# A change to a kernel

A Trainium2 kernel in raw Bass. Each change is traced through the code before it is run; then its result is given, and at the end why.

## The inputs

From the reference program:

~~~python
D_MODEL = 1024
BATCH = 1
SEQ = 2048
DEPTH = 1
DEC_BATCH = 1
DEC_SEQ = 32
PAST_LEN = 1024
CHUNK = 64
MIX_WIDTH = D_MODEL
D_POOL = MIX_WIDTH // 2
POOL_WINDOWS = (2, 4, 8, 16)
POOL_GROUPS = len(POOL_WINDOWS)
POOL_GC = D_POOL // POOL_GROUPS
POOL_HIST = max(POOL_WINDOWS) - 1
D_ATTN = MIX_WIDTH - D_POOL
HEAD_DIM = 64
N_HEADS = D_ATTN // HEAD_DIM
N_KV_HEADS = 2
KV_GROUP = N_HEADS // N_KV_HEADS
N_IDX_HEADS = 8
D_IDX = 32
TOPK_MAX = 256
Q_BLOCK = 128
NUM_BUCKETS = 32
MAX_DISTANCE = 1024
EPS = 1e-6
ATTN_SCALE = HEAD_DIM ** -0.5
INDEX_SCALE = (D_IDX ** -0.5) * (N_IDX_HEADS ** -0.5)
_IN_SIZES = (D_POOL, D_POOL, N_HEADS * HEAD_DIM, N_KV_HEADS * HEAD_DIM, N_KV_HEADS * HEAD_DIM,
             N_IDX_HEADS * D_IDX, D_IDX, N_IDX_HEADS, D_ATTN)
IN_COLS = sum(_IN_SIZES)
_SPLITS = tuple(int(s) for s in np.cumsum(_IN_SIZES)[:-1])
kernel_name = "hybrid_pool_dsa_streaming_step"
_drawn_inputs = setup_inputs
def setup_inputs(seed: int = 0) -> dict:
    key = jax.random.key(seed)
    ks = jax.random.split(key, 16)
    f32 = jnp.float32
    return {
        "x_prompt": jax.random.normal(ks[0], (BATCH, SEQ, D_MODEL), f32),
        "x_sample": jax.random.normal(ks[1], (DEC_BATCH, DEC_SEQ, D_MODEL), f32),
        "cache_k": jax.random.normal(ks[2], (DEPTH, DEC_BATCH, PAST_LEN, N_KV_HEADS, HEAD_DIM), f32),
        "cache_v": jax.random.normal(ks[3], (DEPTH, DEC_BATCH, PAST_LEN, N_KV_HEADS, HEAD_DIM), f32),
        "cache_kidx": jax.random.normal(ks[4], (DEPTH, DEC_BATCH, PAST_LEN, D_IDX), f32),
        "state_pool": jax.random.normal(ks[5], (DEPTH, DEC_BATCH, POOL_HIST, D_POOL), f32),
        "rel_bias": 0.5 * jax.random.normal(ks[6], (NUM_BUCKETS, N_HEADS), f32),
        "g_pre": 1.0 + 0.01 * jax.random.normal(ks[7], (DEPTH, D_MODEL), f32),
        "w_in": jax.random.normal(ks[8], (DEPTH, D_MODEL, IN_COLS), f32) * D_MODEL ** -0.5,
        "w_pool": jax.random.normal(ks[9], (DEPTH, POOL_GROUPS, POOL_GC, POOL_GC), f32) * POOL_GC ** -0.5,
        "pool_scale": 1.0 + 0.01 * jax.random.normal(ks[10], (DEPTH, D_POOL), f32),
        "w_out": jax.random.normal(ks[11], (DEPTH, MIX_WIDTH, D_MODEL), f32) * MIX_WIDTH ** -0.5,
        "g_post": 1.0 + 0.01 * jax.random.normal(ks[12], (DEPTH, D_MODEL), f32),
    }
def setup_inputs(seed=0):
    import zlib
    import numpy as np
    out = dict(_drawn_inputs(seed))
    spreads = {}
    factors = {}
    for name, (base, spread) in spreads.items():
        noise = np.random.default_rng([zlib.crc32(name.encode()), seed]).standard_normal(out[name].shape)
        drawn = base * np.exp(spread * noise) if base else spread * noise
        out[name] = __import__('jax').numpy.asarray(drawn.astype(out[name].dtype))
    for name, factor in factors.items():
        out[name] = (out[name] * factor).astype(out[name].dtype)
    return out
~~~

## The kernel

This version passes the check below. Parts that the changes do not touch are left out, as marked.

~~~python
from contextlib import ExitStack
import numpy as np
import concourse.bass as bass
from concourse import mybir
ALU = mybir.AluOpType
ACT = mybir.ActivationFunctionType
AX = mybir.AxisListType
F32 = mybir.dt.float32
F32R = mybir.dt.float32r
BF16 = mybir.dt.bfloat16
F16 = mybir.dt.float16
I32 = mybir.dt.int32
U32 = mybir.dt.uint32
P = 128
D = 1024
DC = D // P
SEQ, DEC, PAST = 2048, 32, 1024
CHUNK = 64
NPT = SEQ // P
ST = NPT
NT = NPT + 1
TOKENS = NT * P
DPOOL, NG = 512, 4
HIST = 15
UOFF = 16
NH, HD, NKV, GRP = 8, 64, 2, 4
NIH, DI = 8, 32
TOPK = 256
NBUCKETS = 32
EPS = 1e-6
ATTN_SCALE = HD ** -0.5
INDEX_SCALE = (DI ** -0.5) * (NIH ** -0.5)
C_U, C_GA, C_Q, C_K, C_V, C_QI, C_KI, C_WI, C_GB = 0, 512, 1024, 1536, 1664, 1792, 2048, 2080, 2088
COLS = 2600
BASE = {"GB": C_GB, "Q": C_Q, "GA": C_GA, "U": C_U}
FIRST_ORDER = [(kind, g) for g in range(4) for kind in ("GB", "Q", "GA", "U")]
LAST_ORDER = [(kind, g) for g in range(4) for kind in ("U", "GA")] + [(kind, g) for g in range(4) for kind in ("GB", "Q")]
GROUP = DC * P
TMW = C_GB - C_K
BIAS_TILES = 6
BIAS_W = BIAS_TILES * P
GLEN = BIAS_W + P - 1
MASKED = -1e30
UNSEEN = -2.0
LEAST = -3e38
ZOOM_AT = 16
ALL_ROUNDS = 26
EXPONENT = 0x7F800000
INVERSE = float(254 << 23)
MAGIC = float(0x5F3759DF)
EARLY = range(TOPK // P, 6)
SEARCH_PIECES = [(r, r + 2) for r in range(0, ALL_ROUNDS, 2)]
BLOCKS = [(0, 4), (4, 4), (8, 4), (12, 2), (14, 3)]
SHARES = {4: [4, 4, 4, 4], 2: [8, 8], 3: [3, 3, 10]}
def key_tiles(t):
    return t + 1 if t < NPT else PAST // P + 1
def place_of(t):
    return t if t < NPT else PAST // P
def score_chunks(t):
    n = key_tiles(t) * P
    return [(a, min(a + 1024, n)) for a in range(0, n, 1024)]
# ... lines 62 to 64 left out
    def scale(n):
        while unscaled and n:
            steps.append(("WG", *unscaled.pop(0)))
            n -= 1
# ... lines 69 to 71 left out
    def spread(k):
        for _ in range(min(k, len(pending))):
            steps.append(pending.pop(0))
    def project(step, left):
        k = -(-len(pending) // left) if left > 0 else 0
        pieces = [pending.pop(0) for _ in range(min(k, len(pending), 2 * DC if step[0] == "TM" else DC))]
        aside = [short.pop(0) for _ in range(min(len(short), 2))]
        for i, piece in enumerate(aside):
            pieces.insert((i + 1) * (len(pieces) + len(aside) - i) // (len(aside) + 1) if pieces else i, piece)
        inside[step] = pieces
        steps.extend(pieces)
        steps.append(step)
    def seek():
        if seeking:
            steps.append(seeking.pop(0))
            if steps[-1][0] == "SM" and seeking:
                steps.append(seeking.pop(0))
    windows, short = [], []
    def pool_part():
        while windows:
            steps.append(("PD", *windows[0]))
            short.append(("PL", *windows.pop(0)))
    def transposes(t):
        short.extend(("TR", t, part) for part in range(3))
    def settle():
        while short:
            steps.append(short.pop(0))
    def scores(t):
        return [("I", t, h, c) for c in range(len(score_chunks(t))) for h in range(NIH)] if t >= TOPK // P else []
# ... lines 101 to 103 left out
        todo = [(k, b, g) for k, g in (LAST_ORDER if last else FIRST_ORDER)]
# ... lines 105 to 167 left out
def number(steps):
    fa, fg, fd, fi = {}, {}, {}, {}
    for s in steps:
        k = s[0]
        if k == "H":
            fa["H", s[1], 0] = len(fa)
            fa["H", s[1], 1] = len(fa)
        elif k == "TM":
            fa["TM", s[1], 0] = len(fa)
            fa["TM", s[1], 1] = len(fa)
        elif k in ("Q", "U"):
            fa[s] = len(fa)
        elif k in ("GB", "GA"):
            fg[s] = len(fg)
        elif k in ("TR", "PL", "CK", "HIST", "NP"):
            fd[s] = len(fd)
        elif k == "I":
            fi[s] = len(fi)
    return fa, fg, fd, fi
def build(nc, A):
    ctx = ExitStack()
    with ctx:
        keep = {}
        def sb(stack, name, shape, dt):
            return stack.enter_context(nc.sbuf_tensor(name, shape, dt))
        def sem(name):
            return ctx.enter_context(nc.semaphore(name))
        def dram(name, shape, dt=F32):
            return nc.dram_tensor(name, shape, dt, kind="Internal").ap()
        q_dram = [dram(f"q_{part}_scratch", (P, NT, GRP, P)) for part in ("high", "low")]
        gb_dram = dram("gb_scratch", (P, GRP, TOKENS))
        ma_dram = dram("ma_scratch", (P, NG, TOKENS))
        s_dram = dram("s_scratch", (NT, P, SEQ))
        m_dram = dram("mask_scratch", (EARLY[-1] + 1, P, SEQ), BF16)
        g_dram = dram("bias_scratch", (NH, P, GLEN))
        k_dram = dram("sample_keys_scratch", (NKV, P, PAST + P))
        identf = sb(ctx, "identf", [P, P], F32)
        identb = sb(ctx, "identb", [P, P], BF16)
        onesb = sb(ctx, "onesb", [P, P], BF16)
        k2 = [sb(ctx, f"k2_{kv}", [P, SEQ], F32R) for kv in range(NKV)]
        home = sb(ctx, "home", [P, 16 * GROUP + DC * TMW], F32)
        loaded = {name: ctx.enter_context(nc.semaphore(name)) for name in ("eb_in", "v_in", "S_in0")}
        xs_at = nc.sbuf_base
        xs = sb(ctx, "xs", [P, 3, D], F32)
        first_q = [nc.alloc_sbuf_tensor_at(f"first_q{i}", [P, NKV, GRP, P], F32R, offset=xs_at + 4 * D * i)
                   for i in range(3)]
        loaded |= {name: ctx.enter_context(nc.semaphore(name)) for name in ("qh_in0", "qh_in1", "ql_in0")}
        unit = sb(ctx, "unit", [P, NT], F32)
        banks = [ctx.enter_context(nc.psum_tensor(f"bank{i}", [P, 512], F32)) for i in range(4)]
        wide = [ctx.enter_context(nc.psum_tensor(f"wide{i}", [P, 1024], F32)) for i in range(2)]
        phase1(nc, A, sb, sem, identf, identb, onesb, k2, home, loaded, unit, xs, first_q, banks, wide, q_dram, gb_dram,
               ma_dram, s_dram, m_dram, g_dram, k_dram)
        phase2(nc, A, sb, sem, identf, identb, onesb, k2, home, loaded, unit, xs, first_q, banks, wide, q_dram, gb_dram,
               ma_dram, s_dram, m_dram, g_dram, k_dram)
def inverse_root(dve, done, n, ms, y, tmp, ss, scale):
    dve.tensor_scalar(ms, ss, scale, EPS, ALU.mult, ALU.add).then_inc(done, 1)
    n += 1
    dve.wait_ge(done, n)
    dve.tensor_scalar(y.bitcast(I32), ms.bitcast(I32), -0.5, MAGIC, ALU.mult, ALU.add).then_inc(done, 1)
    n += 1
    for _ in range(3):
        dve.wait_ge(done, n)
        dve.tensor_tensor(tmp, y, ms, ALU.mult).then_inc(done, 1)
        n += 1
        dve.wait_ge(done, n)
        dve.scalar_tensor_tensor(tmp, tmp, -0.5, y, ALU.mult, ALU.mult).then_inc(done, 1)
        n += 1
        dve.wait_ge(done, n)
        dve.scalar_tensor_tensor(y, tmp, 1.5, y, ALU.add, ALU.mult).then_inc(done, 1)
        n += 1
    dve.wait_ge(done, n)
    return n
class Search:
    def __init__(self, sb, st, tiles, keys):
        self.above = sb(st, f"above{keys}", [P, keys], BF16)
        self.reach = sb(st, f"reach{keys}", [P, keys], BF16)
        self.cand, self.cnt, self.side, self.room, self.lo, self.hi = (
            sb(st, f"search{keys}_{i}", [P, tiles], F32) for i in range(6))
def half_width(r):
    return 2.0 ** -r
def normalise(dve, done, n, B, scores, units):
    for s, unit in zip(scores, units):
        dve.tensor_scalar(s, s, unit, None, ALU.mult).then_inc(done, 1)
    dve.memset(B.cand[:, 0:len(scores)], 0.0).then_inc(done, 1)
    return n + len(scores) + 1
def recentre(dve, done, n, B, scores):
    m = len(scores)
    dve.wait_ge(done, n)
    for i, s in enumerate(scores):
        dve.tensor_scalar(s, s, B.cand[:, i:i + 1], None, ALU.subtract).then_inc(done, 1)
    dve.wait_ge(done, n + m)
    dve.memset(B.cand[:, 0:m], 0.0).then_inc(done, 1)
    return n + m + 1
# ... lines 261 to 278 left out
def choose(dve, done, n, B, i, s):
    def link(ins):
        nonlocal n
        ins.then_inc(done, 1)
        n += 1
    half = half_width(ALL_ROUNDS - 1)
    col = slice(i, i + 1)
    w = s.shape[1]
    dve.wait_ge(done, n)
    link(dve.tensor_scalar(B.lo[:, col], B.cand[:, col], half, None, ALU.subtract))
    link(dve.tensor_scalar(B.hi[:, col], B.cand[:, col], half, None, ALU.add))
    dve.wait_ge(done, n)
    link(dve.tensor_scalar(B.above[:, 0:w], s, B.hi[:, col], None, ALU.is_gt, ALU.add, accum_out=B.cnt[:, col]))
    link(dve.tensor_scalar(B.reach[:, 0:w], s, B.lo[:, col], None, ALU.is_ge))
    dve.wait_ge(done, n)
    link(dve.tensor_scalar(B.room[:, col], B.cnt[:, col], -1.0, float(TOPK), ALU.mult, ALU.add))
    link(dve.tensor_tensor_scan(s, B.reach[:, 0:w], B.above[:, 0:w], 0.0, ALU.add, ALU.subtract))
    link(dve.tensor_tensor(B.above[:, 0:w], B.reach[:, 0:w], B.above[:, 0:w], ALU.add))
    dve.wait_ge(done, n)
    link(dve.scalar_tensor_tensor(B.reach[:, 0:w], s, B.room[:, col], B.above[:, 0:w],
                                  ALU.is_gt, ALU.is_ge))
    dve.wait_ge(done, n)
    return n
def homes(home):
    EB = home[:, 0:6 * GROUP].rearrange("p (h n) -> p h n", h=NH)
    S0 = home[:, 6 * GROUP:8 * GROUP]
    wout = home[:, 8 * GROUP:16 * GROUP].rearrange("p (c n) -> p c n", c=DC)
    vx = home[:, 16 * GROUP:16 * GROUP + NPT * 3 * HD].rearrange("p (j a d) -> p j a d", j=NPT, a=3)
    ma = home[:, 16 * GROUP + NPT * 3 * HD:16 * GROUP + NPT * 3 * HD + 2 * NG * P]\
        .rearrange("p (i g n) -> p i g n", i=2, g=NG)
    return EB, S0, wout, vx, ma
def load_q_tile(sp, out, part, t, came):
    both = part[:, t].rearrange("(k d) j n -> d k (j n)", k=NKV)
    for half in range(2):
        sp.dma_start(out[half * HD:(half + 1) * HD].rearrange("p k j n -> p k (j n)"), both).then_inc(came, 16)
def phase1(nc, A, sb, sem, identf, identb, onesb, k2, home, loaded, unit, xs, first_q, banks, wide, q_dram, gb_dram, ma_dram,
           s_dram, m_dram, g_dram, k_dram):
    steps, inside = phase1_steps()
    in_projection = {piece for pieces in inside.values() for piece in pieces}
    fa, fg, fd, fi = number(steps)
    norm_order = {s[1]: i for i, s in enumerate(x for x in steps if x[0] == "N")}
    pool_order = {s[1:]: i for i, s in enumerate(x for x in steps if x[0] == "PL")}
    with ExitStack() as st:
        WT = home[:, 16 * GROUP:16 * GROUP + DC * TMW].rearrange("p (c n) -> p c n", c=DC)
        WG = {part: home[:, i * GROUP:(i + 1) * GROUP].rearrange("p (c n) -> p c n", c=DC)
# ... lines 324 to 344 left out
        S = sb(st, "S", [P, 2, 1024], F32)
# ... lines 346 to 349 left out
        U = sb(st, "U", [P, NG, UOFF + 512], F32)
        win = sb(st, "win", [P, 2, UOFF + 512], F32)
        B = Search(sb, st, 1, key_tiles(EARLY[-1]) * P)
# ... lines 353 to 356 left out
        G = sb(st, "G", [NH, GLEN], F32)
# ... lines 358 to 405 left out
        def width(b):
            return BLOCKS[b][1] * P if b < len(BLOCKS) - 1 else 2 * P + DEC
        def span(b):
            return width(b) if b < len(BLOCKS) - 1 else 2 * P + UOFF + DEC
        def place_in_block(t):
            return P * (t - max(t0 for t0, _ in BLOCKS if t0 <= t))
        def index_keys(t):
            return kiT if t < NPT else kiTs
        chunk_order = {(t, c): i for i, (t, c) in enumerate(
            (t, c) for t in range(TOPK // P, NT) for c in range(len(score_chunks(t))))}
        def chunks_to(t):
            return sum(len(score_chunks(u)) for u in range(TOPK // P, t + 1))
        def stores_of(i, n):
            return 16 * len(range(i, n, 2))
        with nc.Block() as block:
            @block.sync
            def _(sp):
                def load_x(i, t):
                    if i >= 3:
                        prev = [u for u in norm_order if norm_order[u] == i - 3][0]
                        sp.wait_ge(fa_full, fa["H", prev, 1] + 1)
                    if t == ST:
                        sp.wait_ge(x_zeroed, 1)
                        sp.dma_start(xs[0:DEC, i % 3, :], A["x_sample"][0]).then_inc(x_in[i % 3], 16)
                    else:
                        sp.dma_start(xs[:, i % 3, :], A["x_prompt"][0, t * P:(t + 1) * P, :]).then_inc(x_in[i % 3], 16)
# ... lines 432 to 461 left out
                def load_ck(j):
                    if j >= 2:
                        sp.wait_ge(ck_split, j - 1)
                    sp.dma_start(ck[:, j % 2, :], A["cache_k"][0, 0, j * P:(j + 1) * P].rearrange("t k d -> t (k d)"))\
                      .then_inc(ck_in[j % 2], 16)
                load_ck(0)
                load_ck(1)
                def store_keys(j):
                    sp.wait_ge(kst_full, j + 1)
                    sp.dma_start(k_dram[:, :, j * P:(j + 1) * P].rearrange("k p n -> p k n"), kst[:, j % 2])\
                      .then_inc(ks_out[j % 2], 16)
# ... lines 473 to 587 left out
            def _(pool):
# ... lines 589 to 598 left out
                for s in steps:
# ... lines 600 to 604 left out
                    elif s[0] == "PD":
                        b, g = s[1:]
                        w = 2 << g
                        T = span(b)
# ... lines 609 to 652 left out
            def _(act):
                def bias_row():
                    act.wait_ge(g_full, 1)
                    act.wait_ge(nfar_done, 1)
                    act.activation(G[:, 0:512], banks[2][0:NH, :], ACT.Exp, bias=nfar[:]).then_inc(g_exp, 1)
                    act.activation(G[:, 512:GLEN], banks[3][0:NH, 0:GLEN - 512], ACT.Exp, bias=nfar[:])\
                       .then_inc(g_exp, 1)
                def store_parts(j):
                    if j >= 2:
                        act.wait_ge(ks_out[j % 2], 16 * (j // 2))
                    return act.activation(kst[:, j % 2].rearrange("p k n -> p (k n)"), banks[3][:, 0:NKV * P], ACT.Copy)\
                              .then_inc(kst_full, 1)
                def turn(k):
                    if k - 1 in low_parts:
                        act.wait_ge(fa_free, k)
                low_parts = {fa[x] for x in steps if x[0] == "Q"}
                for s in steps:
# ... lines 670 to 716 left out
                    elif s[0] == "U":
# ... lines 718 to 723 left out
                        if b == len(BLOCKS) - 1:
                            act.activation(U[:, g, 2 * UOFF + 2 * P:2 * UOFF + 2 * P + DEC], banks[k % 2][:, 2 * P:T], ACT.Copy)
                            T = 2 * P
                        act.activation(U[:, g, UOFF:UOFF + T], banks[k % 2][:, 0:T], ACT.Copy).then_inc(fa_free, 1)
                    elif s[0] in ("GB", "GA"):
                        k = fg[s]
                        T = width(s[1])
# ... lines 731 to 785 left out
            def _(pe):
                def fa_bank(key):
                    k = fa[key]
                    if k >= 2:
                        pe.wait_ge(fa_free, k - 1)
                    return banks[k % 2]
                def fd_bank(key):
                    k = fd[key]
                    if k >= 1:
                        pe.wait_ge(fd_free, k)
                    else:
                        pe.wait_ge(g_exp, 2)
                    return banks[3]
                def contract(out, stationary, moving, pieces=(), by_row_block=None):
                    for c in range(DC):
                        if by_row_block is not None:
                            pe.wait_ge(by_row_block, c + 1)
                        mm = pe.matmul(out, stationary(c), moving(c), start=(c == 0), stop=(c == DC - 1))
                        if c < DC - 1:
                            for piece in pieces[c * len(pieces) // (DC - 1):(c + 1) * len(pieces) // (DC - 1)]:
                                if piece[0] == "I":
                                    score(*piece)
                                else:
                                    aside(*piece)
                    return mm
                def score(_, t, h, c):
                    k = fi["I", t, h, c]
                    a, b = score_chunks(t)[c]
                    if k >= 2:
                        pe.wait_ge(fi_free, k - 1)
                    pe.wait_ge(fd_free, fd["TR", t, 2] + 1)
                    for x in range(a, b, 512):
                        y = min(x + 512, b)
                        mm = pe.matmul(wide[k % 2][:, x - a:y - a], qiT[:, t % 2, h, :], index_keys(t)[:, x:y],
                                       start=True, stop=True)
                    mm.then_inc(fi_full, 1)
                def aside(*s):
# ... lines 823 to 845 left out
                    elif s[0] == "PL":
                        b, g = s[1:]
                        T = width(b)
# ... lines 849 to 852 left out
                        if b == len(BLOCKS) - 1:
                            pe.matmul(bank[:, 2 * P:T], wpool[:, g, :], fin[:, 2 * P + UOFF:2 * P + UOFF + DEC], start=True,
                                      stop=True)
                            T = 2 * P
# ... lines 857 to 862 left out
                for s in steps:
# ... lines 864 to 883 left out
                    elif s[0] in ("Q", "GA", "U", "GB"):
                        b, g = s[1:]
                        T = width(b)
# ... lines 887 to 918 left out
            def _(dve):
                n = 0
                splits = 0
                def split_high(parts, src):
                    dve.tensor_copy(parts[:, :, 0, :].bitcast(F32R), src).then_inc(dve_chain, 1)
                def split_low(parts, src):
                    return dve.tensor_tensor(parts[:, :, 1, :], src, parts[:, :, 0, :], ALU.subtract)
                for s in steps:
# ... lines 927 to 1000 left out
                    elif s[0] in ("GB", "GA"):
                        k = fg[s]
                        T = width(s[1])
# ... lines 1004 to 1032 left out
                    elif s[0] == "I":
# ... lines 1034 to 1042 left out
                        if h == 0:
                            dve.tensor_scalar(row, relu[:, k % 2, 0:b - a], w, None, ALU.mult).then_inc(relu_used, 1)
                            continue
                        dve.wait_ge(relu_used, k)
# ... lines 1047 to 1058 left out
                        if c:
                            dve.tensor_tensor(peak[:, 0:1], peak[:, 0:1], peak[:, 1:2], ALU.max).then_inc(dve_chain, 1)
                            n += 1
                            dve.wait_ge(dve_chain, n)
                        dve.tensor_scalar(unit[:, t:t + 1], peak[:, 0:1], 1e-20, None, ALU.max).then_inc(dve_chain, 1)
                        dve.tensor_scalar(small[:, 3:4], peak[:, 0:1], 1e-20, UNSEEN, ALU.max, ALU.mult)\
                           .then_inc(dve_chain, 1)
                        n += 2
                        dve.wait_ge(dve_chain, n)
                        bits = unit[:, t:t + 1].bitcast(I32)
                        dve.tensor_scalar(bits, bits, EXPONENT, None, ALU.bitwise_and).then_inc(dve_chain, 1)
                        n += 1
                        dve.wait_ge(dve_chain, n)
                        dve.tensor_scalar(bits, bits, -1.0, INVERSE, ALU.mult, ALU.add).then_inc(dve_chain, 1)
                        n += 1
                        blind, x = (slice(0, CHUNK), b - CHUNK) if t < NPT else (slice(0, P), PAST + DEC)
                        unseen = S[blind, i % 2, x - a:b - a]
                        dve.tensor_scalar(unseen, unseen, 0.0, small[blind, 3:4], ALU.mult, ALU.add).then_inc(s_ready, 1)
def phase2(nc, A, sb, sem, identf, identb, onesb, k2, home, loaded, unit, xs, first_q, banks, wide, q_dram, gb_dram, ma_dram,
           s_dram, m_dram, g_dram, k_dram):
    def chunks(t):
        n = key_tiles(t) * P
        return [(a, min(a + 512, n)) for a in range(0, n, 512)]
    def near(t, kt):
        return place_of(t) - kt < BIAS_TILES
    fx, fl, near_count = {}, {}, {}
# ... lines 1085 to 1089 left out
        for kv in range(NKV):
# ... lines 1091 to 1094 left out
    def jobs(t):
        return [(t, kv, kt) for kv in range(NKV) for kt in range(key_tiles(t))] if 0 <= t < NT else []
    def last_fl(t, kv=NKV - 1):
        return fl[t, kv, key_tiles(t) - 1]
    def last_fx(t):
        return fx[t, NH - 1, len(chunks(t)) - 1]
    max_banks = [banks[0][:], banks[1][:], wide[1][:, 512:1024]]
    def maxima_of(t):
        return [(t, h, c) for h in range(NH) for c in range(len(chunks(t)))] if 0 <= t < NT else []
    NSK = PAST // P + 1
    FIRST = EARLY[-1] + 1
    HALVED = 1 + 3 * ZOOM_AT
    def searched(t):
        return FIRST <= t < NT
    def sslot(t):
        return (t - FIRST) % 3
    def in_order(*series):
        placed = []
        for s, (items, first, last) in enumerate(series):
            for i, x in enumerate(items):
                placed.append((first + (last - first) * i / max(len(items), 1), s, i, x))
        return [x for *_, x in sorted(placed, key=lambda e: e[:3])]
    def pe_step(t):
        before = t - 2 if 0 <= t - 2 < NT else None
        outs = [("O", before, i, c) for i in range(2) for c in range(DC)]
        outs = outs if before is not None else []
        return in_order(([("A", *j) for j in jobs(t)], 0.0, 1.0),
                        ([("M", *m) for m in maxima_of(t + 1)], 0.08, 0.78),
                        (outs[:8], 0.04, 0.46), (outs[8:], 0.54, 0.98))
    def dve_step(t):
        u = t + 2
        rounds = [("R", u, r) for r in range(ZOOM_AT, ALL_ROUNDS)] if searched(u) else []
        return in_order((rounds, 0.0, 0.8), ([("M", *m) for m in maxima_of(t + 1)], 0.08, 0.78),
                        ([("I", t - 1)] if 0 <= t - 1 < NT else [], 0.2, 0.2),
                        ([("P", t - 3)] if 0 <= t - 3 < NT else [], 0.5, 0.5),
                        ([("S", t + 1)] if 0 <= t + 1 < NT else [], 0.79, 0.79),
                        ([("C", u)] if searched(u) else [], 0.9, 0.9))
    def act_step(t):
        u = t + 3
        pieces = []
        if searched(u):
            pieces = [("N", u)]
            for r in range(ZOOM_AT):
                pieces += [("K", u, r), ("T", u, r)]
        return in_order(([("E", *j) for j in jobs(t)], 0.0, 1.0), (pieces, 0.02, 0.96),
                        ([("Y", t - 2, 0)] if 0 <= t - 2 < NT else [], 0.5, 0.5),
                        ([("Y", t - 2, 1)] if 0 <= t - 2 < NT else [], 1.0, 1.0))
    with ExitStack() as st:
# ... lines 1143 to 1147 left out
        S = [S0, S1[:, 0, :], S1[:, 1, :]]
        B = Search(sb, st, 1, SEQ)
        mask = sb(st, "mask", [P, 3, SEQ], BF16)
# ... lines 1151 to 1159 left out
        E = sb(st, "E", [P, 4, GRP, P], F32)
        shift = sb(st, "shift", [P, 2, NH, P], BF16)
        osum = sb(st, "osum", [P, 2, 512], F32)
        den = sb(st, "den", [P, 2, 512], F32)
        yT = sb(st, "yT", [P, 2, 4, P], F32)
        sq = sb(st, "sq", [P, 512], BF16)
        mxp = sb(st, "mxp", [P, NH, 4], F32)
        nmax = sb(st, "nmax", [P, NH], F32)
        ss2 = sb(st, "ss2", [P, NT, 2], F32)
        root = sb(st, "root", [P, 4], F32)
        osb = sb(st, "osb", [P, 2, D], F32)
        eb_in, v_in = loaded["eb_in"], loaded["v_in"]
        wout_in = sem("wout_in")
# ... lines 1173 to 1177 left out
        S_used = sem("S_used")
# ... lines 1179 to 1187 left out
        mask_done = sem("mask_done")
        plain_mask = sem("plain_mask")
        fx_full, fx_free = sem("fx_full"), sem("fx_free")
        shift_done = sem("shift_done")
        fl_full, fl_free = sem("fl_full"), sem("fl_free")
        biased = sem("biased")
        pv_step = sem("pv_step")
        sums_out, recip_done = sem("sums_out"), sem("recip_done")
        mean_done, yT_done = sem("mean_done"), sem("yT_done")
        o_full, o_free = sem("o_full"), sem("o_free")
        post_done = sem("post_done")
        res_done = sem("res_done")
        with nc.Block() as block:
            @block.sync
            def _(sp):
                def load_S(t):
                    if not searched(t):
                        return
                    if t >= FIRST + 3:
                        sp.wait_ge(S_used, t - FIRST - 2)
                    n = key_tiles(t) * P
                    sp.dma_start(S[sslot(t)][:, 0:n], s_dram[t, :, 0:n]).then_inc(S_in[sslot(t)], 16)
                def load_mask(t):
                    if t in EARLY:
                        if t >= 3:
                            sp.wait_ge(fl_full, last_fl(t - 3) + 1)
                        n = key_tiles(t) * P
                        sp.dma_start(mask[:, t % 3, 0:n], m_dram[t, :, 0:n]).then_inc(mask_in[t % 3], 16)
                def load_high(t):
                    if t < NT:
                        if t >= 3:
                            sp.wait_ge(fl_full, last_fl(t - 3) + 1)
                        load_q_tile(sp, qh[t % 3][:].bitcast(F32), q_dram[0], t, qh_in[t % 3])
                def load_low(t):
                    if t < NT:
                        if t >= 2:
                            sp.wait_ge(fl_full, last_fl(t - 2) + 1)
                        load_q_tile(sp, ql[t % 2][:].bitcast(F32), q_dram[1], t, ql_in[t % 2])
                load_mask(2)
                load_high(2)
                def load_out_weights(i):
                    sp.dma_start(home[:, (8 + 4 * i) * GROUP:(12 + 4 * i) * GROUP],
                                 A["w_out"][:, 4 * i * GROUP:4 * (i + 1) * GROUP]).then_inc(wout_in, 16)
                for t in range(NT + 3):
                    if t >= 1:
                        load_low(t + 1)
                        load_high(t + 2)
# ... lines 1235 to 1242 left out
                    if 0 <= b < NT:
                        if b >= 2:
                            sp.wait_ge(o_full, 2 * (b - 1))
                        sp.dma_start(ma[:, b % 2], ma_dram[:, :, b * P:(b + 1) * P]).then_inc(ma_in[b % 2], 16)
                    if t == 1:
                        load_S(FIRST + 1)
                        load_S(FIRST + 2)
                        load_out_weights(1)
                        sp.dma_start(gpost[:], A["g_post"].broadcast_to([P, D])).then_inc(gpost_in, 16)
                    if t + 4 >= FIRST + 3:
                        load_S(t + 4)
                    if t >= 3:
                        b = t - 3
                        sp.wait_ge(res_done, b + 1)
                        if b < NPT:
                            sp.dma_start(A["y_prompt"][0, b * P:(b + 1) * P, :], osb[:, b % 2, :])\
                              .then_inc(y_out[b % 2], 16)
                        else:
# ... lines 1261 to 1266 left out
                    if t == 4:
                        sp.wait_ge(vx_set, 2)
                        for kv in range(NKV):
                            sp.dma_start(k2s[kv][:].bitcast(F32), k_dram[kv]).then_inc(ks_in, 16)
                            sp.dma_start(vxs[:, 0:PAST // P, 2 * kv, :],
                                         A["cache_v"][0, 0, :, kv].rearrange("(j p) d -> p j d", p=P))\
                              .then_inc(ks_in, 16)
                            sp.dma_start(vxs[0:DEC, PAST // P, 2 * kv, :], A["new_v_sample"][0, 0, :, kv])\
                              .then_inc(ks_in, 16)
                    load_mask(t + 3)
                for i in range(2):
                    sp.wait_ge(y_out[i], 16 * len(range(i, NT, 2)))
            @block.gpsimd
            def _(pool):
                def mean(t):
                    pool.wait_ge(recip_done, t + 1)
                    pool.tensor_tensor(osum[:, t % 2], osum[:, t % 2], den[:, t % 2], ALU.mult)\
                        .then_inc(mean_done, 1)
                    pool.wait_ge(gb_in[t % 2], 16 * (t // 2 + 1))
                    if t >= 2:
                        pool.wait_ge(o_full, 2 * (t - 1))
                    pool.wait_ge(mean_done, t + 1)
                    pool.tensor_tensor(yT[:, t % 2].rearrange("p j n -> p (j n)"), osum[:, t % 2], gb[:, t % 2],
                                       ALU.mult).then_inc(yT_done, 1)
                def residual(t):
                    r = P if t < NPT else DEC
                    pool.wait_ge(xr_in, 16 * (t + 1))
                    pool.wait_ge(post_done, t + 1)
                    pool.tensor_tensor(osb[0:r, t % 2, :], osb[0:r, t % 2, :], xr[0:r, :], ALU.add)\
                        .then_inc(res_done, 1)
                for t in range(TOPK // P):
                    n = key_tiles(t) * P
                    pool.memset(mask[:, t, 0:n], 0.0).then_inc(plain_mask, 1)
                    pool.wait_ge(plain_mask, 2 * t + 1)
                    pool.memset(mask[0:CHUNK, t, n - CHUNK:n], MASKED).then_inc(plain_mask, 1)
                pool.memset(vx[:, :, 1, :], 2.0).then_inc(vx_set, 1)
                for t in range(FIRST, NT):
                    pool.memset(enough[:, t:t + 1], key_tiles(t) * P - 2.0 * TOPK + 1.5).then_inc(enough_set, 1)
                pool.memset(vxs[:], 2.0).then_inc(vx_set, 1)
                pool.wait_ge(eb_in, 16)
                for t in range(NT + 3):
                    todo = jobs(t)
                    for i in range(len(todo) + 1):
                        if i == len(todo) // 3 and 0 <= t - 1 < NT:
                            mean(t - 1)
                        if i == 2 * len(todo) // 3:
                            if t - 3 >= 0:
                                residual(t - 3)
                        if i < len(todo) and near(t, todo[i][2]):
                            _, kv, kt = todo[i]
                            k = fl[t, kv, kt]
                            off = (place_of(t) - kt) * P
                            pool.wait_ge(fl_free, k + 1)
                            pool.tensor_tensor(E[:, k % 4], E[:, k % 4],
                                               EB[:, kv * GRP:(kv + 1) * GRP, off:off + P], ALU.mult)\
                                .then_inc(biased, 1)
            @block.scalar
            def _(act):
                def take_sums(t, kv):
                    act.wait_ge(pv_step, last_fl(t, kv) + 1)
                    if t >= 2:
                        act.wait_ge(yT_done, t - 1)
                    own = slice(kv * HD, (kv + 1) * HD)
                    other = slice((1 - kv) * HD, (2 - kv) * HD)
                    act.activation(osum[own, t % 2], wide[0][own, kv * 512:(kv + 1) * 512], ACT.Copy)\
                       .then_inc(sums_out, 1)
                    act.activation(den[own, t % 2], wide[0][other, kv * 512:(kv + 1) * 512], ACT.Copy)\
                       .then_inc(sums_out, 1)
                load_q_tile(act, ql[1][:].bitcast(F32), q_dram[1], 1, ql_in[1])
                def halved_by(t, r, part):
                    return HALVED * (t - FIRST) + 1 + 3 * r + part
                act.wait_ge(enough_set, NT - FIRST)
                waiting = []
                for t in range(NT + 2):
                    for kind, *at in act_step(t):
                        if kind == "N":
                            u = at[0]
                            s = S[sslot(u)][:, 0:key_tiles(u) * P]
                            act.wait_ge(S_in[sslot(u)], 16 * ((u - FIRST) // 3 + 1))
                            act.activation(s, s, ACT.Copy, scale=unit[:, u:u + 1]).then_inc(halved, 1)
                        elif kind == "K":
# ... lines 1348 to 1357 left out
                        elif kind == "T":
                            u, r = at
                            if r == 0 and u >= FIRST + 2:
                                act.wait_ge(cand_taken, u - FIRST - 1)
                            act.wait_ge(halved, halved_by(u, r, 1))
                            act.activation(act_side[:], act_sum[:], ACT.Sign, bias=enough[:, u:u + 1])\
# ... lines 1364 to 1381 left out
                        else:
                            _, kv, kt = at
                            k = fl[t, kv, kt]
                            act.wait_ge(fl_full, k + 1)
                            if k >= 4:
                                act.wait_ge(pv_step, k - 3)
                            act.activation(E[:, k % 4], banks[2 + k % 2][:].rearrange("p (j n) -> p j n", j=GRP),
                                           ACT.Exp).then_inc(fl_free, 1)
                            while waiting and last_fl(*waiting[0]) <= k - 2:
                                take_sums(*waiting.pop(0))
                            if kt == key_tiles(t) - 1:
# ... lines 1393 to 1397 left out
            def _(pe):
# ... lines 1399 to 1411 left out
                def logits(t, kv, kt):
                    k = fl[t, kv, kt]
                    if kv == 0 and kt == 0:
                        pe.wait_ge(ql_in[t % 2], 32 * (t // 2 + 1))
                        pe.wait_ge(shift_done, t + 1)
                    if k >= 2:
                        pe.wait_ge(fl_free, k - 1)
# ... lines 1419 to 1425 left out
                    pe.matmul(bank, onesb[:], shift[:, t % 2, kv * GRP:(kv + 1) * GRP], start=False, stop=True)\
                      .then_inc(fl_full, 1)
                def weighted_values(t, kv, kt):
                    k = fl[t, kv, kt]
# ... lines 1430 to 1433 left out
                    if kt == 0 and t >= 1:
                        pe.wait_ge(sums_out, 4 * (t - 1) + 2 * (kv + 1))
                    if k == 0:
                        pe.wait_ge(v_in, 32)
                        pe.wait_ge(vx_set, 1)
                    values = vx if t < NPT else vxs
                    pe.matmul(wide[0][:, kv * 512:(kv + 1) * 512],
                              values[:, kt, kv:kv + 2, :].rearrange("p a d -> p (a d)"),
                              E[:, k % 4].rearrange("p j n -> p (j n)"), start=(kt == 0),
                              stop=(kt == key_tiles(t) - 1)).then_inc(pv_step, 1)
                def output(t, i, c):
                    if i == 0 and c == 0:
# ... lines 1446 to 1473 left out
            def _(dve):
                n = 0
                def link(ins):
                    nonlocal n
                    ins.then_inc(dk, 1)
                    n += 1
                def continue_search(u):
                    nonlocal n
                    dve.wait_ge(halved, HALVED * (u - FIRST + 1))
                    dve.tensor_scalar(B.cand[:], minus_cand[:, u % 2:u % 2 + 1], -1.0, None, ALU.mult)\
                       .then_inc(cand_taken, 1)
                    dve.wait_ge(cand_taken, u - FIRST + 1)
                def set_mask(u):
                    nonlocal n
                    w = key_tiles(u) * P
                    if u > FIRST:
                        dve.wait_ge(mask_done, u - FIRST)
                    n = choose(dve, dk, n, B, 0, S[sslot(u)][:, 0:w])
                    dve.wait_ge(fl_full, last_fl(u - 3) + 1)
                    dve.tensor_scalar(mask[:, u % 3, 0:w], B.reach[:, 0:w], MASKED, None, ALU.mult)\
                       .then_inc(mask_done, 1)
                    dve.memset(B.room[:], 0.0).then_inc(S_used, 1)
                def maximum(t, h, c):
                    if h == 0 and c == 0:
                        if t < TOPK // P:
                            dve.wait_ge(plain_mask, 2 * (t + 1))
                        elif t in EARLY:
                            dve.wait_ge(mask_in[t % 3], 16 * ((t - EARLY[0]) // 3 + 1))
                        else:
                            dve.wait_ge(mask_done, t - FIRST + 1)
                    k = fx[t, h, c]
                    a, b = chunks(t)[c]
                    dve.wait_ge(fx_full, k + 1)
                    if k >= 2:
                        dve.wait_ge(fx_free, k - 1)
                    dve.tensor_tensor_reduce(junk[:, k % 2, 0:b - a], max_banks[k % 3][:, 0:b - a], mask[:, t % 3, a:b],
                                             1.0, LEAST, ALU.add, ALU.max, mxp[:, h, c:c + 1]).then_inc(fx_free, 1)
                def set_shift(t):
                    dve.wait_ge(fx_free, last_fx(t) + 1)
                    link(dve.tensor_reduce(nmax[:], mxp[:, :, 0:len(chunks(t))], AX.X, ALU.max, negate=True))
                    dve.wait_ge(dk, n)
                    if t >= 2:
                        dve.wait_ge(fl_full, last_fl(t - 2) + 1)
                    for h in range(NH):
                        ins = dve.tensor_scalar(shift[:, t % 2, h, :], identb[:], nmax[:, h:h + 1], None, ALU.mult)
                    ins.then_inc(shift_done, 1)
                def invert_sums(t):
                    dve.wait_ge(sums_out, 4 * (t + 1))
                    dve.reciprocal(den[:, t % 2], den[:, t % 2]).then_inc(recip_done, 1)
                def post_norm(t):
                    nonlocal n
                    dve.wait_ge(o_free, 4 * (t + 1))
                    link(dve.tensor_tensor(root[:, 3:4], ss2[:, t, 0:1], ss2[:, t, 1:2], ALU.add))
                    dve.wait_ge(dk, n)
                    n = inverse_root(dve, dk, n, root[:, 0:1], root[:, 1:2], root[:, 2:3], root[:, 3:4], 1.0 / D)
                    dve.wait_ge(gpost_in, 16)
                    dve.scalar_tensor_tensor(osb[:, t % 2], osb[:, t % 2], root[:, 1:2], gpost[:], ALU.mult, ALU.mult)\
                       .then_inc(post_done, 1)
# ... lines 1532 to 1548 left out
INPUTS = ["x_prompt", "x_sample", "cache_k", "cache_v", "cache_kidx", "state_pool", "rel_bias", "g_pre", "w_in",
          "w_pool", "pool_scale", "w_out", "g_post"]
OUTPUTS = {
# ... lines 1552 to 1577 left out
    def ordered(columns):
        return columns.reshape(1, D, NKV, GRP, HD).transpose(0, 1, 3, 2, 4).reshape(1, D, NH * HD)
    def by_partition(rows):
        return rows.reshape(DC, P, -1).transpose(1, 0, 2).reshape(P, -1)
# ... lines 1582 to 1589 left out
def program(nc, arrays):
    A = {n: nc.dram_tensor(n, a.shape, mybir.dt.from_np(a.dtype), kind="ExternalInput").ap() for n, a in arrays.items()}
    for n, shape in OUTPUTS.items():
        A[n] = nc.dram_tensor(n, shape, F32, kind="ExternalOutput").ap()
    build(nc, A)
def kernel(**inputs):
    import concourse.bacc as bacc
    from concourse.bass_utils import run_bass_kernel_spmd
    nc = bacc.Bacc("TRN2", target_bir_lowering=False, num_devices=1, dynamic_dma_scratch_size=1024)
    arrays = layout(inputs)
    program(nc, arrays)
    r = run_bass_kernel_spmd(nc, [arrays], core_ids=[0])
    return tuple(r.results[0][n] for n in OUTPUTS)
~~~

## The check

Each version is built for the chip and then run in the instruction-level simulator with its race detector on. The run must end, and the outputs must be finite and agree with the reference within bounds. A version can fail by a data race, a semaphore race, a deadlock, NaN or inf, wrong values, a read of memory that it has not written, or a refusal by the build. The simulator fills memory that was never written with NaN and refuses most reads of bytes that still belong to an earlier tile. The race detector takes semaphore waits and drains, with what follows from them, as order. Queue order serves between TensorE's matmuls and transposes, except in the row-tile case below; on another engine it does not order a compute instruction's write after an earlier compute instruction's read, whatever the distance. It also counts as data races, when nothing orders them, two engines on one PSUM bank and 32-partition quadrant, reads included; two matmuls from different row tiles of one tiling mode into one bank and quadrant; and two Pool instructions in which different Q7 cores both read or both write the same 16 partitions, the cores being counted from each operand's start partition. A wait on an engine's compute instruction covers its earlier compute instructions. Most reads of SBUF or PSUM bytes last written under another tensor's name are refused, padding included.

## Change 1, to the kernel above

~~~diff
--- before.py
+++ after.py
@@ -201,6 +201,7 @@
         m_dram = dram("mask_scratch", (EARLY[-1] + 1, P, SEQ), BF16)
         g_dram = dram("bias_scratch", (NH, P, GLEN))
         k_dram = dram("sample_keys_scratch", (NKV, P, PAST + P))
+        r_dram = dram("reciprocal_scratch", (2, NKV, 1, GRP * P))
         identf = sb(ctx, "identf", [P, P], F32)
         identb = sb(ctx, "identb", [P, P], BF16)
         onesb = sb(ctx, "onesb", [P, P], BF16)
@@ -216,9 +217,9 @@
         banks = [ctx.enter_context(nc.psum_tensor(f"bank{i}", [P, 512], F32)) for i in range(4)]
         wide = [ctx.enter_context(nc.psum_tensor(f"wide{i}", [P, 1024], F32)) for i in range(2)]
         phase1(nc, A, sb, sem, identf, identb, onesb, k2, home, loaded, unit, xs, first_q, banks, wide, q_dram, gb_dram,
-               ma_dram, s_dram, m_dram, g_dram, k_dram)
+               ma_dram, s_dram, m_dram, g_dram, k_dram, r_dram)
         phase2(nc, A, sb, sem, identf, identb, onesb, k2, home, loaded, unit, xs, first_q, banks, wide, q_dram, gb_dram,
-               ma_dram, s_dram, m_dram, g_dram, k_dram)
+               ma_dram, s_dram, m_dram, g_dram, k_dram, r_dram)
 def inverse_root(dve, done, n, ms, y, tmp, ss, scale):
     dve.tensor_scalar(ms, ss, scale, EPS, ALU.mult, ALU.add).then_inc(done, 1)
     n += 1
@@ -312,7 +313,7 @@
     for half in range(2):
         sp.dma_start(out[half * HD:(half + 1) * HD].rearrange("p k j n -> p k (j n)"), both).then_inc(came, 16)
 def phase1(nc, A, sb, sem, identf, identb, onesb, k2, home, loaded, unit, xs, first_q, banks, wide, q_dram, gb_dram, ma_dram,
-           s_dram, m_dram, g_dram, k_dram):
+           s_dram, m_dram, g_dram, k_dram, r_dram):
     steps, inside = phase1_steps()
     in_projection = {piece for pieces in inside.values() for piece in pieces}
     fa, fg, fd, fi = number(steps)
@@ -1075,7 +1076,7 @@
                         unseen = S[blind, i % 2, x - a:b - a]
                         dve.tensor_scalar(unseen, unseen, 0.0, small[blind, 3:4], ALU.mult, ALU.add).then_inc(s_ready, 1)
 def phase2(nc, A, sb, sem, identf, identb, onesb, k2, home, loaded, unit, xs, first_q, banks, wide, q_dram, gb_dram, ma_dram,
-           s_dram, m_dram, g_dram, k_dram):
+           s_dram, m_dram, g_dram, k_dram, r_dram):
     def chunks(t):
         n = key_tiles(t) * P
         return [(a, min(a + 512, n)) for a in range(0, n, 512)]
@@ -1104,6 +1105,7 @@
     NSK = PAST // P + 1
     FIRST = EARLY[-1] + 1
     HALVED = 1 + 3 * ZOOM_AT
+    FOLDED = range(4, NPT - 1)
     def searched(t):
         return FIRST <= t < NT
     def sslot(t):
@@ -1125,7 +1127,7 @@
         u = t + 2
         rounds = [("R", u, r) for r in range(ZOOM_AT, ALL_ROUNDS)] if searched(u) else []
         return in_order((rounds, 0.0, 0.8), ([("M", *m) for m in maxima_of(t + 1)], 0.08, 0.78),
-                        ([("I", t - 1)] if 0 <= t - 1 < NT else [], 0.2, 0.2),
+                        ([("I", t - 1)] if 0 <= t - 1 < NT else [], *((0.45, 0.45) if t - 1 in FOLDED else (0.2, 0.2))),
                         ([("P", t - 3)] if 0 <= t - 3 < NT else [], 0.5, 0.5),
                         ([("S", t + 1)] if 0 <= t + 1 < NT else [], 0.79, 0.79),
                         ([("C", u)] if searched(u) else [], 0.9, 0.9))
@@ -1163,6 +1165,7 @@
         den = sb(st, "den", [P, 2, 512], F32)
         yT = sb(st, "yT", [P, 2, 4, P], F32)
         sq = sb(st, "sq", [P, 512], BF16)
+        folded = sb(st, "folded", [P, 2, NH], F32)
         mxp = sb(st, "mxp", [P, NH, 4], F32)
         nmax = sb(st, "nmax", [P, NH], F32)
         ss2 = sb(st, "ss2", [P, NT, 2], F32)
@@ -1193,6 +1196,8 @@
         biased = sem("biased")
         pv_step = sem("pv_step")
         sums_out, recip_done = sem("sums_out"), sem("recip_done")
+        folded_in = [sem(f"folded_in{i}") for i in range(2)]
+        folded_out, spread_in = sem("folded_out"), sem("spread_in")
         mean_done, yT_done = sem("mean_done"), sem("yT_done")
         o_full, o_free = sem("o_full"), sem("o_free")
         post_done = sem("post_done")
@@ -1225,6 +1230,19 @@
                         load_q_tile(sp, ql[t % 2][:].bitcast(F32), q_dram[1], t, ql_in[t % 2])
                 load_mask(2)
                 load_high(2)
+                def fold(t):
+                    i, turn = t % 2, t - FOLDED[0]
+                    sp.wait_ge(sums_out, 4 * (t + 1))
+                    for kv in range(NKV):
+                        sp.dma_start(folded[kv * HD:(kv + 1) * HD, i],
+                                     den[kv * HD:kv * HD + 1, i].rearrange("p (a n) -> p a n", a=HD))\
+                          .then_inc(folded_in[i], 16)
+                    sp.wait_ge(recip_done, t + 1)
+                    sp.dma_start(r_dram[i].rearrange("k o (a n) -> (k o a) n", a=HD), folded[:, i]).then_inc(folded_out, 16)
+                    sp.wait_ge(folded_out, 16 * (turn + 1))
+                    for kv in range(NKV):
+                        sp.dma_start(den[kv * HD:(kv + 1) * HD, i], r_dram[i, kv].broadcast_to([HD, GRP * P]))\
+                          .then_inc(spread_in, 16)
                 def load_out_weights(i):
                     sp.dma_start(home[:, (8 + 4 * i) * GROUP:(12 + 4 * i) * GROUP],
                                  A["w_out"][:, 4 * i * GROUP:4 * (i + 1) * GROUP]).then_inc(wout_in, 16)
@@ -1274,12 +1292,17 @@
                             sp.dma_start(vxs[0:DEC, PAST // P, 2 * kv, :], A["new_v_sample"][0, 0, :, kv])\
                               .then_inc(ks_in, 16)
                     load_mask(t + 3)
+                    if t - 1 in FOLDED:
+                        fold(t - 1)
                 for i in range(2):
                     sp.wait_ge(y_out[i], 16 * len(range(i, NT, 2)))
             @block.gpsimd
             def _(pool):
                 def mean(t):
-                    pool.wait_ge(recip_done, t + 1)
+                    if t in FOLDED:
+                        pool.wait_ge(spread_in, 32 * (t - FOLDED[0] + 1))
+                    else:
+                        pool.wait_ge(recip_done, t + 1)
                     pool.tensor_tensor(osum[:, t % 2], osum[:, t % 2], den[:, t % 2], ALU.mult)\
                         .then_inc(mean_done, 1)
                     pool.wait_ge(gb_in[t % 2], 16 * (t // 2 + 1))
@@ -1304,10 +1327,18 @@
                     pool.memset(enough[:, t:t + 1], key_tiles(t) * P - 2.0 * TOPK + 1.5).then_inc(enough_set, 1)
                 pool.memset(vxs[:], 2.0).then_inc(vx_set, 1)
                 pool.wait_ge(eb_in, 16)
+                def scale_mask(u):
+                    w = key_tiles(u) * P
+                    pool.wait_ge(S_used, u - FIRST + 1)
+                    pool.wait_ge(fl_full, last_fl(u - 3) + 1)
+                    pool.tensor_scalar(mask[:, u % 3, 0:w], B.reach[:, 0:w], MASKED, 1.0, ALU.mult, ALU.mult)\
+                        .then_inc(mask_done, 1)
                 for t in range(NT + 3):
+                    if searched(t + 1):
+                        scale_mask(t + 1)
                     todo = jobs(t)
                     for i in range(len(todo) + 1):
-                        if i == len(todo) // 3 and 0 <= t - 1 < NT:
+                        if i == (2 if t - 1 in FOLDED else 1) * len(todo) // 3 and 0 <= t - 1 < NT:
                             mean(t - 1)
                         if i == 2 * len(todo) // 3:
                             if t - 3 >= 0:
@@ -1489,9 +1520,6 @@
                     if u > FIRST:
                         dve.wait_ge(mask_done, u - FIRST)
                     n = choose(dve, dk, n, B, 0, S[sslot(u)][:, 0:w])
-                    dve.wait_ge(fl_full, last_fl(u - 3) + 1)
-                    dve.tensor_scalar(mask[:, u % 3, 0:w], B.reach[:, 0:w], MASKED, None, ALU.mult)\
-                       .then_inc(mask_done, 1)
                     dve.memset(B.room[:], 0.0).then_inc(S_used, 1)
                 def maximum(t, h, c):
                     if h == 0 and c == 0:
@@ -1514,12 +1542,16 @@
                     dve.wait_ge(dk, n)
                     if t >= 2:
                         dve.wait_ge(fl_full, last_fl(t - 2) + 1)
-                    for h in range(NH):
-                        ins = dve.tensor_scalar(shift[:, t % 2, h, :], identb[:], nmax[:, h:h + 1], None, ALU.mult)
-                    ins.then_inc(shift_done, 1)
+                    dve.tensor_tensor(shift[:, t % 2], identb[:].rearrange("p (a n) -> p a n", a=1).broadcast_to([P, NH, P]),
+                                      nmax[:].rearrange("p (h n) -> p h n", n=1).broadcast_to([P, NH, P]), ALU.mult)\
+                       .then_inc(shift_done, 1)
                 def invert_sums(t):
-                    dve.wait_ge(sums_out, 4 * (t + 1))
-                    dve.reciprocal(den[:, t % 2], den[:, t % 2]).then_inc(recip_done, 1)
+                    if t in FOLDED:
+                        dve.wait_ge(folded_in[t % 2], 32 * (1 + (t - FOLDED[0]) // 2))
+                        dve.reciprocal(folded[:, t % 2], folded[:, t % 2]).then_inc(recip_done, 1)
+                    else:
+                        dve.wait_ge(sums_out, 4 * (t + 1))
+                        dve.reciprocal(den[:, t % 2], den[:, t % 2]).then_inc(recip_done, 1)
                 def post_norm(t):
                     nonlocal n
                     dve.wait_ge(o_free, 4 * (t + 1))
~~~

### Trace

1. Hunks in order.
 - `r_dram`, shape (2, NKV, 1, 512), is added and passed to both phases.
 - `FOLDED = range(4, NPT - 1)` is tiles 4 to 14.
 - `dve_step`: `("I", t - 1)` moves from 0.2 to 0.45 for folded tiles.
 - SBUF `folded` [P, 2, 8] F32 is added, 64 bytes per partition.
 - Semaphores `folded_in[0..1]`, `folded_out` and `spread_in` are added.
 - SP gains `fold(t)`, called at the end of loop trip t as `fold(t - 1)`.
 - Pool `mean` waits on `spread_in` for folded tiles, and its place moves to `2 * len(todo) // 3`.
 - Pool gains `scale_mask`, at the head of each trip with `searched(t + 1)`. The DVE mask write and its `fl_full` wait are removed from `set_mask`.
 - `set_shift` becomes one broadcast `tensor_tensor`.
 - `invert_sums` takes the reciprocal of `folded` for folded tiles.

2. `set_shift`: `identb` viewed as [128, 1, 128] and `nmax` as [128, 8, 1] are both broadcast to [128, 8, 128]. Output `shift[:, t % 2]` has that shape. Value at (p, h, n) is identb[p, n] * nmax[p, h], the same product as the eight `tensor_scalar` calls. Both inputs are in SBUF and start at partition 0, so the different-quadrant hazard in the Trainium skill's VectorE page does not arise. `nmax` is ready by `dve.wait_ge(dk, n)`, and the slot is free by `fl_full` of t - 2, which stays. This closes.

3. Mask move, writer side. `choose` ends in `dve.wait_ge(done, n)`, so `B.reach` is complete before `dve.memset(B.room[:], 0.0).then_inc(S_used, 1)`. Pool waits `S_used >= u - FIRST + 1`; with FIRST = 6 and u = 6 that is 1, the first memset. The removed `fl_full` wait returns in `scale_mask` as `pool.wait_ge(fl_full, last_fl(u - 3) + 1)`. For u = 6 the slot is 0, last used by tile 3, whose logits are then done. Tile 3's maxima are ordered too, since its logits waited `shift_done`, which follows `fx_free`. The last u is 16, slot 1, after tile 13.

4. Mask move, reader side. `maximum` waits `mask_done >= t - FIRST + 1`, now raised only by Pool, in order. Does the next `choose` overwrite `B.reach` while Pool reads it? `if u > FIRST: dve.wait_ge(mask_done, u - FIRST)` precedes `choose`, so for u = 7 it waits for Pool's first mask write. Whether the rounds (`halve`, left out) write `B.reach` is not printed. No printed line shows a race.

5. Could `scale_mask` stall the loop? In Pool trip 5 it waits for `set_mask(6)`, which DVE issues late in its step 4 (`("C", u)` at 0.9, u = 6). DVE step 4 needs maxima of tile 5, whose mask is loaded by DMA, plus reciprocals of tile 3, which is not folded. Pool's trip 4 work is already issued. No cycle comes from this wait itself.

6. The fold's bytes. `den[own]` holds 64 identical rows of 512 sums, since the `vx` middle block is constant. A single row of 512 becomes 64 partitions of 8 in `folded`. The source keeps its one partition in dim 0, and the destination's dim 0 is the partitions. `r_dram[i]` as (k o a) n is 128 rows of 8, in the same order. The spread returns 512 values to each half. All 128 partitions of `folded[:, i]` are written before the reciprocal. DRAM is read back only after `folded_out >= 16 * (turn + 1)`. Values are sound.

7. Counts: tile 4 has i = 0 and `folded_in[0] >= 32 * (1 + 0)`; tile 5 has i = 1 and 32 * (1 + 0); tile 6 has 32 * 2; tile 14 has 32 * 6. Two DMAs of 16 per tile agree. `spread_in` is 32 for tile 4 and 32 * 11 for tile 14. `recip_done` rises once per tile in both branches, so t + 1 stays right.

8. Now the order of waits on SP and Pool. On SP, the trip t body holds:
 `if t >= 3:` / `b = t - 3` / `sp.wait_ge(res_done, b + 1)`
 and only afterwards `load_mask(t + 3)` and then `fold(t - 1)`. In trip 5, b = 2, so SP needs `res_done >= 3` before it can start `fold(4)`.

9. Who makes `res_done` reach 3? Pool's `residual(t)` raises it once each. `residual(t - 3)` is issued in Pool trip t: `residual(0)` in trip 3, `residual(1)` in trip 4, `residual(2)` in trip 5. So SP trip 5 needs the third, from Pool trip 5.

10. Pool trip 5: `todo = jobs(5)` has NKV * 6 = 12 entries. For `t - 1 = 4`, which is in FOLDED, the mean is placed at i = 2 * 12 // 3 = 8. The residual is placed at i = 2 * 12 // 3 = 8 as well. In the loop body the `mean(t - 1)` test is printed first, so Pool issues `mean(4)` and then `residual(2)`.

11. `mean(4)` starts with `pool.wait_ge(spread_in, 32 * (4 - 4 + 1))`, that is 32. The only increments of `spread_in` are the last two DMAs of `fold`, and the first call is `fold(4)` in SP trip 5. Each stream takes its own waits in program order, so Pool cannot pass to `residual(2)`.

12. Is there any other source that could break the loop? `res_done` is raised in the printed lines only by `residual`; `spread_in` only by `fold`. The SP wait is not conditional beyond `t >= 3`. Thus SP holds `res_done >= 3` with the value at 2, and Pool holds `spread_in >= 32` with the value at 0. Each waits for what the other issues next. In the version before, the mean stood at len // 3 and waited only on DVE's `recip_done`, so SP's output loop had no such dependence.

13. Correction to step 5: its wait is harmless alone, but Pool passes it and then stops eight jobs later. With Pool stopped, tile 5's remaining biased jobs stop, and PE and ACT stop with them. DVE's `invert_sums(4)` also stops, because `fold(4)` never fills `folded`.

14. Before trip 5 no fold has run. The only early changes are the shift broadcast and, in trip 5, the first `scale_mask`, both ordered in steps 2 to 4. The space growth is small. The operands are SBUF or DRAM ones, and Pool touches no PSUM.

15. Weighing: the cycle between SP's `res_done` wait and Pool's `spread_in` wait follows from fixed program order and holds on every schedule, at the first folded tile. A race through unseen search lines, or a build objection to a view, is only possible. The forecast is a hang in trip 5.

Verdict before the run: it deadlocks (chance of passing: 3 in 100).

### Result

The version deadlocked.

~~~text
DeadlockException: Deadlock detected!
simulate(): machine quiescent with 23 timeline(s) still parked — deadlock:
  Core 0: SP waits for PL, PL waits for SP.
  Core 0: SP is stuck at I-7180 (DMACopy, kernel.py:1276): res_done (Sem231) is 2 and must be >= 3. PL I-7567 (TensorTensor, kernel.py:1318) would add 1, but comes 4 instructions after I-7560, where PL is stuck; 14 more instructions would add to it.
  Core 0: PL
~~~

## Trying a fix

Steps 8 to 12 found this cycle: SP's `res_done` is 2 of 3 in trip 5, and the message's `residual(2)` at I-7567 follows I-7560 in `mean(4)`. Its last line is cut. `fold` must precede the `res_done` wait; swapping Pool's calls alone leaves DVE's `invert_sums(4)` before `post_norm(2)`.

~~~diff
--- before.py
+++ after.py
@@ -1270,4 +1270,6 @@
                     if t + 4 >= FIRST + 3:
                         load_S(t + 4)
+                    if t - 1 in FOLDED:
+                        fold(t - 1)
                     if t >= 3:
                         b = t - 3
@@ -1293,6 +1295,4 @@
                               .then_inc(ks_in, 16)
                     load_mask(t + 3)
-                    if t - 1 in FOLDED:
-                        fold(t - 1)
                 for i in range(2):
                     sp.wait_ge(y_out[i], 16 * len(range(i, NT, 2)))
~~~

In SP trip 5, `fold(4)` now needs only `sums_out` 20 and `recip_done` 5. DVE reaches that reciprocal at 0.45, while Pool stops only at job 8 of 12, and the loads for this work were issued earlier. `spread_in` then frees `mean(4)` and `residual(2)`. Counts and space are unchanged. The main risk is a fault the hang hid: left-out search rounds writing `B.reach` while Pool reads it. A pass is likelier. Chance of passing: 77 in 100.

The patched version passed the check.

The run confirms, in the simulator and not on a chip, that the early `fold` removes the deadlock. The patch cures it and keeps the whole change. In SP's queue the store of tile t - 3 now stands behind the fold. "`fold` must precede the `res_done` wait" is too strict: by the printed lines, `residual(t - 3)` before `mean(t - 1)` on Pool, together with `("P", t - 3)` before `("I", t - 1)` on DVE, would also open the cycle (not run). The forecast's "needs only" omits `folded_out`, which SP also awaits inside `fold`. "the loads for this work were issued earlier" rests partly on left-out lines, as does the `B.reach` risk.

## Why change 1 failed

The rule comes from the code's program order: a wait closes a cycle when what it awaits stands behind another wait that needs this stream's later work. Before the change, `mean` stood at a third of the jobs and awaited DVE's `recip_done`, so Pool could reach `residual(2)` before SP passed its output wait of trip 5. A chip would hang too (not run): the Trainium skill's debugging page names unsatisfiable semaphore waits as a cause.

The trace in hindsight. Steps 8 to 11 decided it, and they hold. One clause of step 12 is false: the earlier `mean` did not wait only on `recip_done`, since its second multiply also waits on `gb_in`, on `mean_done` and, from t = 2, on `o_full`. The verdict does not rest on it, because the patched version keeps those waits and passes.

Step 12 finds the cycle on SP and Pool alone. A second one lay beside it on DVE, where a folded tile's `("I", t - 1)` at 0.45 stands before `("P", t - 3)` at 0.5, and `residual(t - 3)` waits for the latter's `post_done`. Calling the fold before the `res_done` wait opens both.

Step 4 left open whether `halve`, left out, could write `B.reach` while Pool reads it. The patched version keeps that mask move and passes the race detector, which settles it for the simulator only. The same pass settles there the views and the fold's values in steps 2 and 6.

To carry over. When a new round trip makes one engine wait on another engine's queue, list the waits issued ahead of the new work on that queue, and check that none needs an instruction standing behind the new wait on the first engine, or behind a wait on any third engine that the round trip passes through.
